# A change to a kernel

A Trainium2 kernel in Tile for eight cores. Each change is traced through the code before it is run; then its result is given, and at the end why.

## The inputs

From the reference program:

~~~python
D_MODEL = 1024
BATCH = 1
SEQ = 512
DEPTH = 1
CHUNK = 64
Q_BLOCK = 128
HEAD_DIM = 64
ROT_DIM = HEAD_DIM // 4
ROPE_THETA = 500000.0
RMS_EPS = 1e-6
A_HEADS = 4
A_QK_DIM = HEAD_DIM
A_V_DIM = 2 * HEAD_DIM
A_WIDTH = A_HEADS * A_V_DIM
B_HEADS = 8
B_QK_DIM = HEAD_DIM
B_LATENT = 128
B_OUT_DIM = HEAD_DIM
B_WIDTH = B_HEADS * B_OUT_DIM
IDX_HEADS = 8
IDX_DIM = 64
IDX_TOPK_MAX = 256
MIX_WIDTH = A_WIDTH + B_WIDTH
IN_SIZES = (A_HEADS * A_QK_DIM, A_HEADS * A_QK_DIM, A_HEADS * A_QK_DIM, A_HEADS * A_QK_DIM,
            A_HEADS * A_V_DIM,
            B_HEADS * B_QK_DIM, B_QK_DIM, B_LATENT, IDX_HEADS * IDX_DIM, IDX_DIM, IDX_HEADS)
N_IN = sum(IN_SIZES)
N_EXPERTS = 32
TOP_K = 4
D_FF = D_MODEL
SWIGLU_LIMIT = 7.0
SWIGLU_ALPHA = 1.702
EXPERT_BLOCK = 256
kernel_name = "hybrid_diffattn_dsa_moe_block"
_drawn_inputs = setup_float32
def setup_float32(seed: int = 0) -> dict:
    key = jax.random.key(0)
    ks = jax.random.split(key, 24)
    def nrm(k, shape, scale):
        return jax.random.normal(k, shape, jnp.float32) * scale
    D = D_MODEL
    return {
        "x": nrm(ks[0], (BATCH, SEQ, D), 1.0),
        "c": nrm(ks[1], (BATCH, D), 1.0),
        "norm1_g": 1.0 + nrm(ks[2], (DEPTH, D), 0.02),
        "norm2_g": 1.0 + nrm(ks[3], (DEPTH, D), 0.02),
        "w_ada": nrm(ks[4], (DEPTH, D, 6 * D), D ** -0.5),
        "b_ada": nrm(ks[5], (DEPTH, 6 * D), 0.02),
        "w_in": nrm(ks[6], (DEPTH, D, N_IN), D ** -0.5),
        "w_out": nrm(ks[7], (DEPTH, MIX_WIDTH, D), MIX_WIDTH ** -0.5),
        "a_q_norm_g": 1.0 + nrm(ks[8], (DEPTH, A_QK_DIM), 0.02),
        "a_k_norm_g": 1.0 + nrm(ks[9], (DEPTH, A_QK_DIM), 0.02),
        "a_lambda": nrm(ks[10], (DEPTH, 4, A_QK_DIM), 0.1),
        "a_sub_g": 1.0 + nrm(ks[11], (DEPTH, A_V_DIM), 0.02),
        "b_q_norm_g": 1.0 + nrm(ks[12], (DEPTH, B_QK_DIM), 0.02),
        "b_k_norm_g": 1.0 + nrm(ks[13], (DEPTH, B_QK_DIM), 0.02),
        "b_kv_norm_g": 1.0 + nrm(ks[14], (DEPTH, B_LATENT), 0.02),
        "b_w_uv": nrm(ks[15], (DEPTH, B_HEADS, B_LATENT, B_OUT_DIM), B_LATENT ** -0.5),
        "router_w": nrm(ks[16], (DEPTH, D, N_EXPERTS), D ** -0.5),
        "router_b": nrm(ks[17], (DEPTH, N_EXPERTS), 0.01),
        "w_gate": nrm(ks[18], (DEPTH, N_EXPERTS, D, D_FF), D ** -0.5),
        "b_gate": nrm(ks[19], (DEPTH, N_EXPERTS, D_FF), 0.01),
        "w_up": nrm(ks[20], (DEPTH, N_EXPERTS, D, D_FF), D ** -0.5),
        "b_up": nrm(ks[21], (DEPTH, N_EXPERTS, D_FF), 0.01),
        "w_down": nrm(ks[22], (DEPTH, N_EXPERTS, D_FF, D), D_FF ** -0.5),
        "b_down": nrm(ks[23], (DEPTH, N_EXPERTS, D), 0.01),
    }
def setup_float32(seed=0):
    import zlib
    import numpy as np
    out = dict(_drawn_inputs(seed))
    spreads = {}
    factors = {'a_q_norm_g': 5.706,
     'a_k_norm_g': 6.586,
     'b_q_norm_g': 8.0,
     'b_k_norm_g': 8.0,
     'b_kv_norm_g': 4.006,
     'router_b': 3.878,
     'b_gate': 28.45,
     'b_up': 35.23,
     'b_down': 31.874,
     'norm2_g': 2.901,
     'a_sub_g': 6.411}
    for name, (base, spread) in spreads.items():
        noise = np.random.default_rng([zlib.crc32(name.encode()), seed]).standard_normal(out[name].shape)
        drawn = base * np.exp(spread * noise) if base else spread * noise
        out[name] = __import__('jax').numpy.asarray(drawn.astype(out[name].dtype))
    for name, factor in factors.items():
        out[name] = (out[name] * factor).astype(out[name].dtype)
    return out
def setup_inputs():
    return {k: jnp.asarray(v).astype(jnp.bfloat16) for k, v in setup_float32(0).items()}
~~~

## The kernel

This version passes the check below. Parts that the changes do not touch are left out, as marked.

~~~python
import math
import numpy as np
import ml_dtypes
import concourse.bass as bass
import concourse.tile as tile
from concourse import mybir
BF = mybir.dt.bfloat16
F16 = mybir.dt.float16
F32 = mybir.dt.float32
I32 = mybir.dt.int32
AF = mybir.ActivationFunctionType
OP = mybir.AluOpType
AX = mybir.AxisListType
GROUPS = [list(range(8))]
EPS = 1e-6
NEG = -1.0e9
def input_shard_spec():
    s8 = ("core_a", "core_b", "hbm")
    return {
        "x": (None, s8, None),
        "w_ada": (None, None, s8),
        "b_ada": (None, s8),
# ... lines 23 to 75 left out
def kernel(tc, ins, outs):
# ... lines 77 to 85 left out
    V, S, T, P, Y = nc.vector, nc.scalar, nc.tensor, nc.gpsimd, nc.sync
    mm = T.matmul
    def bc(ap, n):
        return ap.unsqueeze(2).to_broadcast([ap.shape[0], ap.shape[1], n])
    def bm(ap, n):
        return ap.unsqueeze(1).to_broadcast([ap.shape[0], n, ap.shape[1]])
    def allgather(dst, src, pattern, stream=None):
        with tc.collective(replica_groups=GROUPS, shared_outs=[dst], sems=1, stream=stream) as cc:
            (r,) = cc.sems
            cc.remote_dma_broadcast_einops(dst, src, remote_sem=r, repeat=pattern)
            trig = cc.last_trigger
            cc.wait_inc(r, 16, acquire=[dst])
        return trig
    def alltoall(dst, src, pattern, stream=None):
        with tc.collective(replica_groups=GROUPS, shared_outs=[dst], sems=1, stream=stream) as cc:
            (r,) = cc.sems
            cc.remote_dma_broadcast_einops(dst, src, remote_sem=r, rearrange=pattern)
            cc.wait_inc(r, 16, acquire=[dst])
    ENG = mybir.EngineType
    SYNC = mybir.DependencyInfo(mybir.DependencyClass.Sync, mybir.DependencyReason.DATA)
    def after(load, other):
        tc.add_manual_dep(load.ins, other.ins.name, SYNC, reason="the send goes first")
    RING = 12
    with tc.sbuf_pool(name="cst", bufs=1) as cp, tc.sbuf_pool(name="ring", bufs=RING) as rp, \
            tc.psum_pool(name="ps", bufs=8) as pp, tc.sbuf_pool(name="late", bufs=1) as pl:
        def bank(dt=F32, n=512):
            return pp.tile([128, n], dt, name="bank", tag="bank")
        def view(ps, n):
            return ps[:, 0:64 * n].rearrange("p (c t) -> p c t", t=64)
        def unit():
            return rp.tile([128, 8, 512], BF, name="u", tag="u")
        pid = Y.partition_id()
        pc = cp.tile([128, 314], F32, name="pc")
        mrow = cp.tile([1, 512], BF, name="mrow")
        c16 = cp.tile([128, 256], F16, name="c16")
        cbf = cp.tile([128, 640], BF, name="cbf")
        id16, rot16 = c16[:, 0:128], c16[:, 128:256]
        idb, blkb, upb, repb = cbf[:, 0:128], cbf[:, 128:256], cbf[:, 256:384], (cbf[:, 384:512], cbf[:, 512:640])
        ctab, stab, mcol, sel, idf = pc[:, 0:64], pc[:, 64:128], pc[:, 128:132], pc[:, 132:136], pc[:, 136:264]
        anti, want = pc[0:49, 264:313], pc[0:1, 313:314]
        onesb = cp.tile([128, 128], BF, name="onesb")
        epst = cp.tile([128, 1], F32, name="epst")
        modall = cp.tile([128, 8, 6], F32, name="modall")
        ebias = cp.tile([128, 96], F32, name="ebias")
        x1T = cp.tile([128, 8, 64], F32, name="x1T")
        md = modall[:].rearrange("p r f -> p (r f)")
        hall = cp.tile([128, 8, 8, 64], BF, name="hall")
        gall = cp.tile([32, 8, 64], BF, name="gall")
        selg = cp.tile([32, 4], BF, name="selg")
        h2 = pl.tile([128, 8, 64], F32, name="h2")
        h2h = pl.tile([128, 8, 64], F16, name="h2h")
        h2l = pl.tile([128, 8, 64], F16, name="h2l")
        h2b = pl.tile([128, 8, 64], BF, name="h2b")
        lgs = pl.tile([64, 4, 32], F32, name="lgs")
        v8r = pl.tile([64, 8], F32, name="v8r")
        nm = pl.tile([64, 4], F32, name="nm")
        cni = cp.tile([1, 8], I32, name="cni")
        cnx = cp.tile([1, 1], I32, name="cnx")
        gown = pl.tile([32, 64], BF, name="gown")
        rows2 = pl.tile([96, 128], BF, name="rows2")
        rotf = cp.tile([128, 128], F32, name="rotf")
        rw = pl.tile([128, 8, 32], BF, name="rw")
        rb = pl.tile([1, 32], BF, name="rb")
        dum = pl.tile([128, 1], F32, name="dum")
        dall = pl.tile([128, 8, 1], F32, name="dall")
        def rsq(dst, src, inv_n, tmp):
            S.activation(tmp, src, AF.Ln, bias=epst[:src.shape[0], :], scale=inv_n)
            S.activation(dst, tmp, AF.Exp, scale=-0.5)
# ... lines 154 to 158 left out
        def ghalf(e, hf):
            order.append(("g", e, hf))
            order.append(("u", e, hf))
# ... lines 162 to 167 left out
        def load_unit(dep=None, part=(0, 8)):
            kind, e, hf = key = order[0]
            if part[0] == 0:
                units[key] = unit()
            if part[1] == 8:
                order.pop(0)
            a_, b_ = part
            src = {"g": wgv, "u": wuvv, "d": wdv}[kind]
            i = Y.dma_start(out=units[key][:, a_:b_], in_=src[e, :, a_:b_, 512 * hf:512 * hf + 512])
            if dep is not None:
                after(i, dep)
        wrk = {ENG.PE, ENG.Activation, ENG.DVE, ENG.SP}
        with tc.manual_schedule(engines=wrk), tc.sbuf_pool(name="pa", bufs=1) as pa, tc.sbuf_pool(name="pw", bufs=1) as pw:
            xt = pa.tile([64, 1024], BF, name="xt")
            rowc = pa.tile([8, 128], BF, name="rowc")
            rows1 = pa.tile([22, 128], BF, name="rows1")
            rows3 = pa.tile([6, 128], BF, name="rows3")
            wuv = pa.tile([128, 8, 64], BF, name="wuv")
            lamv = pa.tile([128, 256], BF, name="lamv")
            def rowsof(ap, n):
                return ap.rearrange("o (r q) -> (o r) q", q=n)
            S.preload_act_table_set("natural_log_exp_and_others")
# ... lines 190 to 192 left out
            zrow = pa.tile([1, 256], BF, name="zrow")
# ... lines 194 to 198 left out
            def adav(k):
                u = ada[0 if k < 4 else 1][:].rearrange("p a b -> p (a b)")
                return u[:, (k % 4) * 768:(k % 4) * 768 + 768]
            def ldada(g_):
                Y.dma_start(out=ada[g_][:].rearrange("p a b -> p (a b)")[:, 0:3072].rearrange("p (k n) -> p k n", n=768),
                            in_=wav[:, 4 * g_:4 * g_ + 4, :])
# ... lines 205 to 217 left out
            wv_ = ins["w_in"][0].rearrange("(k p) n -> p k n", p=128)
            def ld(dst, lo, hi, dep=None):
                i = Y.dma_start(out=dst, in_=wv_[:, :, lo:hi])
                if dep is not None:
                    after(i, dep)
# ... lines 223 to 226 left out
            def warm(n, dep=None, cols=512):
                ps = bank()
                for i in range(n):
                    w_ = mm(ps[:, 0:cols], lhsT=idb, rhs=cbf[:, 0:cols], start=True, stop=True)
                    if dep is not None and i == 0:
                        after(w_, dep)
            tp = bank(BF)
            T.transpose(tp[:, 0:8], rowc[:], idb[0:8, 0:8])
            csl = pa.tile([128, 8], F32, name="csl")
            sl = pa.tile([128, 8], F32, name="sl")
            sl2 = pa.tile([128, 8], F32, name="sl2")
            shl = pa.tile([128, 8, 2], F16, name="shl")
# ... lines 239 to 248 left out
            xr = pa.tile([64, 1024], F32, name="xr")
            ssx = pa.tile([64, 1], F32, name="ssx")
            rx = pa.tile([64, 4], F32, name="rx")
# ... lines 252 to 265 left out
            cols = cp.tile([128, 28], F32, name="cols")
# ... lines 267 to 270 left out
            mown = pa.tile([128, 6], F32, name="mown")
# ... lines 272 to 288 left out
            gq = pa.tile([128, 4], F32, name="gq")
            V.tensor_scalar(gq[:], cols[:, 22:26], 0.125, None, OP.mult)
            gsub = pa.tile([128, 1], F32, name="gsub")
# ... lines 292 to 294 left out
            idf2 = pa.tile([128, 64], F32, name="idf2")
            V.tensor_tensor(idf2[:], repb[0][:, 0:64], repb[1][:, 0:64], OP.add)
            ikp = pa.tile([128, 2, 64], F16, name="ikp")
            qih = pa.tile([128, 4, 128], F16, name="qih")
            qil = pa.tile([128, 4, 128], F16, name="qil")
            qbd = pa.tile([128, 8, 128], F16, name="qbd")
            qbl = pa.tile([128, 8, 128], F16, name="qbl")
# ... lines 302 to 305 left out
            blkf = pa.tile([128, 128], F32, name="blkf")
            V.tensor_copy(blkf[:], blkb)
            onesf = pa.tile([128, 1], F32, name="onesf")
            V.memset(onesf[:], 1.0)
            ikall = pa.tile([128, 2, 8, 64], F16, name="ikall")
            kall = pa.tile([128, 10, 8, 64], F16, name="kall")
            vall = pa.tile([128, 5, 8, 64], F16, name="vall")
            kp = pa.tile([128, 10, 64], F16, name="kp")
            vp = pa.tile([128, 5, 64], F16, name="vp")
            g1c = pa.tile([128, 8], F32, name="g1c")
            V.scalar_tensor_tensor(g1c[:], md[:, 8:16], 1.0, n1g, OP.add, OP.mult)
            hT = [pa.tile([128, 4, 64], F32, name="hT%d" % i) for i in range(2)]
            hhi = [pa.tile([128, 4, 64], F16, name="hhi%d" % i) for i in range(2)]
            hlo = [pa.tile([128, 4, 64], F16, name="hlo%d" % i) for i in range(2)]
# ... lines 320 to 326 left out
            V.tensor_tensor(hlo[1][:], hT[1][:], hhi[1][:], OP.subtract)
            def proj(dst, w, col, m, hs):
                n = len(hs) * 8
                i = 0
                for h in hs:
                    for k in range(8):
                        mm(dst, lhsT=w[:, k, col:col + m], rhs=h[k // 4][:, k % 4, :], start=(i == 0), stop=(i == n - 1))
                        i += 1
            def ropemm(raw, nch):
                rp_ = bank()
                mm(rp_[:, 0:nch * 64], lhsT=rotf[:], rhs=raw, start=True, stop=True)
                return view(rp_, nch)
            def sbuf(ps, nch, eng=None):
                raw = pw.tile([128, nch, 64], F32, name="raw%d" % nch)
                S.copy(raw[:], view(ps, nch))
                return raw[:]
            def sumsq(ps, nch, ones, dt=F32):
                sq = pw.tile([128, 5 if dt == F32 else 8, 64], dt, name="sq%d" % (dt == F32), tag="sq%d" % (dt == F32))
                S.activation(sq[:, 0:nch], ps, AF.Square)
                ss = bank()
                mm(ss[:, 0:nch * 64], lhsT=ones, rhs=sq[:, 0:nch], start=True, stop=True)
                return view(ss, nch)
            def rstd(ssv, nch, inv_n):
                ln = pw.tile([128, 5, 64], F32, name="ln")
                rs = pw.tile([128, 5, 64], F32, name="rs")
                rsq(rs[:, 0:nch], ssv, inv_n, ln[:, 0:nch])
                return rs
# ... lines 354 to 359 left out
            i1 = pa.tile([128, 64], F32, name="i1")
            i2 = pa.tile([128, 64], F32, name="i2")
# ... lines 362 to 367 left out
            cf = front.__enter__()
            def share(i, dst, src, pattern):
                cf.remote_dma_broadcast_einops(dst, src, remote_sem=cf.sems[i], repeat=pattern)
                trig = cf.last_trigger
                cf.wait_inc(cf.sems[i], 16, acquire=[dst])
                return trig
            share(0, ikall[:], ikp[:], "R p a t -> S p a R t")
# ... lines 375 to 400 left out
            t1 = pw.tile([128, 5, 64], F32, name="t1")
            t2 = pw.tile([128, 5, 64], F32, name="t2")
# ... lines 403 to 409 left out
            wsel = pa.tile([128, 4], F32, name="wsel")
# ... lines 411 to 414 left out
            wdg = pa.tile([128, 4, 64], F32, name="wdg")
# ... lines 416 to 418 left out
            rels = {}
            def halves(ap, h):
                return ap.rearrange("p (r h t) -> p r h t", h=2, t=32)[:, :, h, :]
            def sc_qk(j):
                ps = bank()
                for i, (a, b) in enumerate(((qih, 0), (qih, 1), (qil, 0))):
                    mm(ps[:], lhsT=a[:, j, :], rhs=ikall[:, b], start=(i == 0), stop=(i == 2))
                rels[j] = pw.tile([128, 512], F32, name="rel%d" % j, tag="rel%d" % j)
                S.activation(rels[j][:], ps[:], AF.Relu)
            def sc_w(j):
                for h in range(2):
                    mm(sph[64 * h:64 * h + 64, :], lhsT=wdg[:, j, :], rhs=halves(rels[j][:], h), start=False, stop=(j == 3))
            mm(sph, lhsT=onesb[0:1, :], rhs=halves(mrow[:], 0), start=True, stop=False)
            sqk = pw.tile([128, 512], F32, name="sqk", tag="rel3")[:, 0:320].rearrange("p (c t) -> p c t", t=64)
# ... lines 433 to 441 left out
            kn = pw.tile([128, 5, 64], F32, name="kn")
# ... lines 443 to 449 left out
            t1 = pw.tile([128, 5, 64], F32, name="t1")
            t2 = pw.tile([128, 5, 64], F32, name="t2")
# ... lines 452 to 460 left out
            sc0 = pa.tile([128, 256], F32, name="sc0")
            S.copy(sc0[:], sph)
            ROUNDS = 11
            wka = pa.tile([128, 256], F32, name="wka")
            wkb = pa.tile([128, 256], F32, name="wkb")
            selb = pa.tile([128, 256], BF, name="selb")
            lst = pa.tile([128, 8 * ROUNDS], F32, name="lst")
            lts = pa.tile([49, 128], F32, name="lts")
            mgd = pa.tile([128, 49], F32, name="mgd")
            thr = pa.tile([128, 1], F32, name="thr")
            cnt = pa.tile([128, 1], F32, name="cnt")
            bad = pa.tile([1, 1], I32, name="bad")
            fulla, fullb = xr[:, 0:512], xr[:, 512:1024]
            def topk():
                cur = sph
                for r in range(ROUNDS):
                    v8 = lst[:, 8 * r:8 * r + 8]
                    yield V.max(v8, cur)
                    nxt = wka if r % 2 == 0 else wkb
                    if r < ROUNDS - 1:
                        yield V.match_replace(nxt[:], v8, cur, -3.0e38)
                    cur = nxt[:]
            def topk_end1():
                lt = bank()
                T.transpose(lt[0:49, 0:128], lst[:, 39:88], idf)
                V.tensor_copy(lts[:, 0:64], lt[0:49, 64:128])
                V.tensor_copy(lts[:, 64:128], lt[0:49, 0:64])
            def topk_end1b():
                rv = bank()
                mm(rv[:, 0:49], lhsT=lts[:], rhs=anti, start=True, stop=True)
                V.tensor_tensor(mgd[:], rv[:, 0:49], lst[:, 39:88], OP.min)
                V.tensor_reduce(thr[:], mgd[:], AX.X, OP.max)
                V.tensor_scalar(thr[:], thr[:], 0.5 * NEG, None, OP.max)
                V.tensor_scalar(wka[:], sc0[:], thr[:, 0:1], 0.0, OP.is_ge, OP.add, accum_out=cnt[:])
            def topk_end2():
                tot = bank()
                mm(tot[0:1, 0:1], lhsT=cnt[:], rhs=onesf[:], start=True, stop=True)
                V.tensor_scalar(selb[:], sc0[:], thr[:, 0:1], NEG, OP.is_lt, OP.mult)
                V.tensor_scalar(bad[:], tot[0:1, 0:1], want, None, OP.not_equal)
# ... lines 500 to 519 left out
            def step(n):
                for _ in range(n):
                    i = next(tk, None)
                    if i is not None:
                        last[0] = i
            def qproj(u, cs, ps):
                for c in cs:
                    proj(view(ps, 4)[:, c, :], u, 128 * c, 128, both)
            def qfin1(gi, psq, rs):
                kn = pw.tile([128, 512], F32, name="qkn%d" % (gi // 2), tag="rel%d" % (gi // 2))[:, 0:256].rearrange("p (c t) -> p c t", t=64)
                V.scalar_tensor_tensor(kn, psq, gq[:, gi:gi + 1], rs[:, 0:4], OP.mult, OP.mult)
                t1 = pw.tile([128, 512], F32, name="qt%d" % (gi // 2), tag="rel%d" % (2 + gi // 2))[:, 0:256].rearrange("p (c t) -> p c t", t=64)
                P.tensor_tensor(t1, kn, bm(ctab, 4), OP.mult)
                return t1, ropemm(kn, 4)
            def qfin2(half, t1, rpv):
                t2 = pw.tile([128, 4, 64], F32, name="qu%d" % half, tag="qu")
                V.tensor_tensor(t2[:], rpv, bm(stab, 4), OP.mult)
                P.tensor_tensor(t1, t1, t2[:], OP.add)
                for hf in range(2):
                    pr, cr = slice(64 * hf, 64 * hf + 64), slice(64 * hf, 64 * hf + 64)
                    S.copy(qbd[pr, 4 * half:4 * half + 4, cr], t1[pr])
                    P.tensor_tensor(qbl[pr, 4 * half:4 * half + 4, cr], t1[pr], qbd[pr, 4 * half:4 * half + 4, cr], OP.subtract)
# ... lines 542 to 568 left out
            lp = pa.tile([128, 2, 64], F32, name="lp")
            l2 = pa.tile([128, 2], F32, name="l2")
            neglam = pa.tile([128, 1], F32, name="neglam")
            lv = lamv[:].rearrange("p (a b d) -> p a b d", a=2, b=2)
            wuvs = pa.tile([128, 512], F16, name="wuvs")
# ... lines 574 to 580 left out
            vtok = pa.tile([128, 4, 512], F16, name="vtok")
            vb = pa.tile([128, 4, 512], F16, name="vb")
            g2c = pa.tile([128, 8], F32, name="g2c")
            P.tensor_scalar(g2c[:], md[:, 32:40], 1.0, None, OP.add)
            P.tensor_tensor(g2c[:], g2c[:], n2g, OP.mult)
            lgc = pa.tile([64, 32], F32, name="lgc")
            rc2 = pa.tile([64, 2], F32, name="rc2")
            shf = pa.tile([128, 8], F16, name="shf")
            shr = pa.tile([128, 8], F32, name="shr")
            shb = pa.tile([128, 2, 8, 64], F16, name="shb")
# ... lines 591 to 594 left out
            mx = pa.tile([128, 8], F32, name="mx")
            sm = pa.tile([128, 8], F32, name="sm")
            rc = pa.tile([128, 8], F32, name="rc")
            dg = pa.tile([128, 8, 128], F16, name="dg")
            pj = {}
            def vtokens(kb):
                tp = bank(F16, 512)
                for c in range(4):
                    T.transpose(tp[:, 128 * c:128 * c + 128], vall[:, c, 2 * kb:2 * kb + 2, :], id16)
                S.copy(vtok[:, kb, :], tp[:, 0:512])
            def vlat(kb):
                ps = bank()
                mm(ps[:], lhsT=vall[:, 4, 2 * kb:2 * kb + 2, :], rhs=wuvs[:], start=True, stop=True)
                S.copy(vb[:, kb, :], ps[:])
            def scores(j):
                ps = bank()
                kc = min(j, 4)
                mm(ps[:], lhsT=qbd[:, j, :], rhs=kall[:, kc], start=True, stop=False)
                mm(ps[:], lhsT=qbd[:, j, :], rhs=kall[:, 5 + kc], start=False, stop=False)
                if j < 4:
                    mm(ps[:], lhsT=onesb[0:1, :], rhs=mrow[:], start=False, stop=False)
                mm(ps[:], lhsT=qbl[:, j, :], rhs=kall[:, kc], start=False, stop=(j < 4))
                return ps
            def rowmax(j, ps):
                V.tensor_reduce(mx[:, j:j + 1], ps[:], AX.X, OP.max, negate=True)
            def expo(j, ps):
                p = pw.tile([128, 512], F16, name="p%d" % (j % 4))
                S.activation(p[:], ps[:], AF.Exp, bias=mx[:, j:j + 1], accum_out=sm[:, j:j + 1])
                pj[j] = p
            def diag(j):
                V.reciprocal(rc[:, j:j + 1], sm[:, j:j + 1])
                if 2 <= j < 4:
                    V.tensor_scalar(dg[:, j, :], id16, rc[:, j:j + 1], neglam[:, 0:1], OP.mult, OP.mult)
                else:
                    V.tensor_scalar(dg[:, j, :], id16, rc[:, j:j + 1], None, OP.mult)
            def transmm(js):
                ps = bank()
                for kb in range(4):
                    for i, j in enumerate(js):
                        mm(ps[:, 128 * kb:128 * kb + 128], lhsT=pj[j][:, 128 * kb:128 * kb + 128], rhs=dg[:, j, :],
                           start=(i == 0), stop=(i == len(js) - 1))
                return ps
            def transev(ps, nm_, eng):
                pt = pw.tile([128, 4, 128], F16, name=nm_, tag=nm_)
                dst = pt[:].rearrange("p a b -> p (a b)")
                if eng is S:
                    S.copy(dst, ps[:])
                else:
                    V.tensor_copy(dst, ps[:])
                return pt
            abA = pa.tile([128, 4, 64], F16, name="abA")
            abB = [pa.tile([128, 2, 64], F16, name="abB%d" % i) for i in range(2)]
# ... lines 647 to 684 left out
            for half in range(2):
                mm(mps[half][:, 0:256], lhsT=onesb[0:1, :], rhs=zrow[:], start=True, stop=False)
            def outp(src, ks, sp):
                for half in range(2):
                    for dch in range(4):
                        for i, k in enumerate(ks):
                            mm(view(mps[half], 4)[:, dch, :], lhsT=uo[half][:, k, 128 * dch:128 * dch + 128], rhs=src[:, i, :],
                               start=False, stop=(sp and k == ks[-1] and dch == 3))
# ... lines 693 to 727 left out
            sq = pw.tile([128, 8, 64], BF, name="sqx", tag="sq0")
            ss = bank()
            sc = bank()
            xg = [pw.tile([128, 512], F32, name="xg%d" % i, tag="rel%d" % i)[:, 0:256].rearrange("p (c t) -> p c t", t=64) for i in range(2)]
            mx1 = pw.tile([128, 512], F32, name="mx1", tag="rel2")[:, 0:256].rearrange("p (c t) -> p c t", t=64)
# ... lines 733 to 745 left out
            r2 = pa.tile([128, 2, 64], F32, name="r2")
# ... lines 747 to 782 left out
        with tc.manual_schedule(engines=moe), tc.sbuf_pool(name="pm", bufs=1) as pm:
            while len(order) > 24 - RING:
                load_unit(tr_g)
            iot = pm.tile([128, 256], BF, name="iot")
            P.iota(iot[:], pattern=[[1, 256]], base=1, channel_multiplier=0, allow_small_or_imprecise_dtypes=True)
            xe = [pm.tile([128, 8, 256], BF, name="xe%d" % i) for i in range(2)]
            gt = [pm.tile([128, 8, 256], BF, name="gt%d" % i) for i in range(2)]
            ut = pm.tile([128, 8, 256], BF, name="ut")
            th = pm.tile([128, 8, 256], BF, name="th")
            ty = [pm.tile([128, 8, 256], BF, name="ty%d" % i) for i in range(2)]
            y = [pm.tile([128, 2, 1024], BF, name="y%d" % i) for i in range(3)]
            pt = [pm.tile([128, 2, 512], BF, name="ptm%d" % i) for i in range(4)]
            pe = [pm.tile([128, 4, 256], BF, name="pe%d" % i) for i in range(4)]
            pg = pm.tile([128, 4, 256], BF, name="peg")
            p01 = pm.tile([128, 8, 512], BF, name="p01")
            S.activation(nm[:, 3:4], nm[:, 1:2], AF.Tanh)
            after(V.memset(th[:, :, 0:128], 0.0), op_g)
            for t_ in (th[:, :, 128:256], gt[0][:], ut[:], gt[1][:], ty[0][:], ty[1][:], y[0][:, 1], y[1][:, 1], y[2][:, 1]):
                after(P.memset(t_.bitcast(F32), 0.0), tr_g)
            for i in range(4):
                after(P.memset(pt[i][:, 1, 0:1], 0.0), tr_g)
            x1p = pm.tile([128, 8, 64], F32, name="x1p")
            h2t = [pm.tile([128, 4, 512], BF, name="h2t%d" % i) for i in range(2)]
            go = pm.tile([128, 4, 4], F32, name="go")
            mk = pm.tile([128, 4, 4], BF, name="mk")
            ovd = nc.dram_tensor("overflow_part", [128, 8, 512], BF)
            cnm = pm.tile([1, 1], F32, name="cnm")
            posx = pm.tile([128, 4, 1], F32, name="posx")
            gox = pm.tile([128, 4, 1], F32, name="gox")
            ebx = pm.tile([128, 3, 8], F32, name="ebx")
            gsc = pm.tile([128, 8], F32, name="gsc")
            pos = pm.tile([128, 4, 4], F32, name="pos")
# ... lines 815 to 817 left out
            def h2tok_t(b):
                tpb[b] = bank(BF, 1024)
                for dch in range(8):
                    T.transpose(tpb[b][:, 128 * dch:128 * dch + 128], hall[:, dch, 2 * b:2 * b + 2, :], idb)
            def h2tok_c(b):
                S.copy(h2t[0][:, b, :], tpb[b][:, 0:512])
                V.tensor_copy(h2t[1][:, b, :], tpb[b][:, 512:1024])
# ... lines 825 to 840 left out
            nreg = {}
            cnt_ = {}
            def load_counts(nm_, eng, kind, at=slice(0, 4), top=256):
                cnt_[nm_] = nc.values_load_multi_w_load_instructions(cni[0:1, at], engines=[kind], min_val=1, max_val=top,
                                                                         skip_runtime_bounds_check_because="the counts are clamped to 1..256 as they are written")[1]
            def regs(nm_, eng, e, shapes):
                srs = [eng.shape_register(8 * i + e) for i in range(len(shapes))]
                eng.move_shape(srs, [f(cnt_[nm_][e]) for f in shapes])
                for i, r in enumerate(srs):
                    nreg[nm_, 4 * i + e] = r
            def sh_n(n):
                return [(1, n)]
            def sh_half(n):
                return [(1, n), (256, 4)]
            def sh_512(n):
                return [(1, ((n - 1) >> 7) * 511 + 1)]
            def sh_128(n):
                return [(1, ((n - 1) >> 7) * 127 + 1)]
            def regs_t(e):
                regs("t", T, e, (sh_n, sh_512, sh_128))
            def regs_s(e):
                regs("s", S, e, (sh_n, sh_512))
            def regs_v(e):
                regs("v", V, e, (sh_n, sh_half))
            def onehot(e):
                for b in range(4):
                    V.tensor_scalar(pe[e][:, b, :], iot[:], pos[:, b, e:e + 1], None, OP.is_equal)
# ... lines 868 to 883 left out
            V.tensor_copy(ebias[:], tp[:, 0:96])
            def dyn(ap, nm_, i):
                return ap.shape_from_register(nreg[nm_, i])
            def gather(e):
                x_, pe_ = xe[e % 2], pe[e]
                for dch in range(8):
                    ps = bank()
                    for b in range(4):
                        mm(dyn(ps[:, 0:256], "t", e), lhsT=h2t[dch // 4][:, b, 128 * (dch % 4):128 * (dch % 4) + 128],
                           rhs=dyn(pe_[:, b, :], "t", e), start=(b == 0), stop=(b == 3))
                    if dch % 4 != 1:
                        S.activation(dyn(x_[:, dch, :], "s", e), dyn(ps[:, 0:256], "s", e), AF.Copy)
                    else:
                        V.tensor_copy(dyn(x_[:, dch, :], "v", e), dyn(ps[:, 0:256], "v", e))
            def scatter_onehot(e):
                for b in range(4):
                    S.activation(pg[:, b, :], pe[e][:, b, :], AF.Copy, scale=go[:, b, e:e + 1])
            def scatter_t(e):
                pt_ = pt[e]
                tpp = bank(BF, 1024)
                for b in range(4):
                    T.transpose(tpp[:, 128 * b:128 * b + 128], pg[:, b, 0:128], idb)
                S.copy(pt_[:, 0, :], tpp[:, 0:512])
                ps = bank()
                for b in range(4):
                    mm(dyn(ps[:, 128 * b:128 * b + 128], "t", 8 + e), lhsT=pg[:, b, 128:256], rhs=dyn(idb, "t", 8 + e), start=True, stop=True)
                S.activation(dyn(pt_[:, 1, :], "s", 4 + e), dyn(ps[:], "s", 4 + e), AF.Copy)
            def gateup(e, hf):
                x_, a = xe[e % 2], gt[e % 2]
                for f in range(4 * hf, 4 * hf + 4):
                    pg_, pu_ = bank(), bank()
                    for dst, kind in ((pg_, "g"), (pu_, "u")):
                        w = units[kind, e, hf][:, :, 128 * (f % 4):128 * (f % 4) + 128]
                        for k in range(8):
                            mm(dyn(dst[:, 0:256], "t", e), lhsT=w[:, k, :], rhs=dyn(x_[:, k, :], "t", e), start=(k == 0), stop=(k == 7))
                    gd, ud = dyn(a[:, f, :], "v", e), dyn(ut[:, f, :], "v", e)
                    V.tensor_scalar(gd, dyn(pg_[:, 0:256], "v", e), ebias[:, 8 * e + f:8 * e + f + 1], 7.0, OP.add, OP.min)
                    V.tensor_scalar(ud, dyn(pu_[:, 0:256], "v", e), ebias[:, 32 + 8 * e + f:33 + 8 * e + f], 7.0, OP.add, OP.min)
                    S.activation(dyn(th[:, f, :], "s", e), dyn(a[:, f, :], "s", e), AF.Tanh, scale=0.851)
                ff = slice(4 * hf, 4 * hf + 4)
                uh = dyn(ut[:, ff, :], "v", 4 + e)
                V.tensor_scalar(uh, uh, -7.0, 1.0, OP.max, OP.add)
            def swish(e, hf):
                a, ff, c0 = gt[e % 2], slice(4 * hf, 4 * hf + 4), slice(0, 128)
                V.tensor_tensor(ut[:, ff, c0], ut[:, ff, c0], a[:, ff, c0], OP.mult)
                V.scalar_tensor_tensor(a[:, ff, c0], th[:, ff, c0], 1.0, ut[:, ff, c0], OP.add, OP.mult)
                au, aa, at = (t_[:, ff, 128:256] for t_ in (ut, a, th))
                with tc.If(cnt_["p"][e] > 128, preferred_fallthrough_block=False):
                    P.tensor_tensor(au, au, aa, OP.mult)
                    P.tensor_tensor(at, at, au, OP.mult)
                    P.tensor_tensor(aa, at, au, OP.add)
            def down(e, chunks=range(8)):
                a, t_ = gt[e % 2], ty[e % 2]
                for dch in chunks:
                    w = units["d", e, dch // 4][:, :, 128 * (dch % 4):128 * (dch % 4) + 128]
                    ps = bank()
                    for f in range(8):
                        mm(dyn(ps[:, 0:256], "t", e), lhsT=w[:, f, :], rhs=dyn(a[:, f, :], "t", e), start=(f == 0), stop=(f == 7))
                    bia = ebias[:, 64 + 8 * e + dch:65 + 8 * e + dch]
                    if dch % 2 == 0:
                        V.tensor_scalar(dyn(t_[:, dch, :], "v", e), dyn(ps[:, 0:256], "v", e), 0.5, bia, OP.mult, OP.add)
                    else:
                        S.activation(dyn(t_[:, dch, :], "s", e), dyn(ps[:, 0:256], "s", e), AF.Identity, scale=0.5, bias=bia)
            def totok(e, hvs=(0, 1)):
                t_, y_ = ty[e % 2], y[e % 3]
                for q in hvs:
                    tpy = bank(BF)
                    for i in range(4):
                        T.transpose(tpy[:, 128 * i:128 * i + 128], t_[:, 4 * q + i, 0:128], idb)
                    if q == 0:
                        S.copy(y_[:, 0, 0:512], tpy[:, 0:512])
                    else:
                        V.tensor_copy(y_[:, 0, 512:1024], tpy[:, 0:512])
                for q in hvs:
                    ps = bank()
                    for i in range(4):
                        mm(dyn(ps[:, 128 * i:128 * i + 128], "t", 8 + e), lhsT=t_[:, 4 * q + i, 128:256], rhs=dyn(idb, "t", 8 + e), start=True, stop=True)
                    S.activation(dyn(y_[:, 1, 512 * q:512 * q + 512], "s", 4 + e), dyn(ps[:], "s", 4 + e), AF.Copy)
            def combine(es, dch, extra=None):
                ps = bank()
                n = len(es)
                for i, e in enumerate(es):
                    mm(ps[:], lhsT=y[e % 3][:, 0, 128 * dch:128 * dch + 128], rhs=pt[e][:, 0, :], start=(i == 0), stop=False)
                if extra is not None:
                    mm(ps[:], lhsT=idb, rhs=extra, start=False, stop=False)
                for i, e in enumerate(es):
                    mm(dyn(ps[:], "t", 4 + e), lhsT=y[e % 3][:, 1, 128 * dch:128 * dch + 128], rhs=dyn(pt[e][:, 1, :], "t", 4 + e), start=False, stop=(i == n - 1))
                return ps
# ... lines 972 to 976 left out
            with tc.If(more > 0):
                xo, to, po = xe[1][:], gt[1][:], pt[3]
                gv, uv, tv = ut[:, 0, :], ut[:, 1, :], th[:, 0, :]
                dt_, yt = ty[1][:, 0, :], ty[1][:, 1, :].rearrange("p (c d) -> p c d", c=2)
                st = [y[i][:].rearrange("p a b -> p (a b)")[:, 0:1024].rearrange("p (k n) -> p k n", k=8) for i in range(3)]
# ... lines 982 to 984 left out
                V.tensor_copy(gsc[:].rearrange("p (k two) -> p k two", two=2)[:, :, 1], md[:, 40:48].rearrange("p (k two) -> p k two", two=2)[:, :, 1])
                def one(ap, i):
                    return ap[:, bass.ds(i, 1), :].rearrange("p o n -> p (o n)")
                def stage(dst, src, ei, i):
                    P.dma_start(out=dst, in_=src[bass.ds(ei, 1), :, :, bass.ds(i * 128, 128)].rearrange("o p k n -> (o p) k n"))
                with tc.For_i(0, 4, 1) as ei:
# ... lines 991 to 1035 left out
            for e in range(4):
# ... lines 1037 to 1046 left out
                if e > 0:
                    down(e - 1)
                    scatter_onehot(e)
# ... lines 1050 to 1057 left out
                scatter_t(e)
                if e > 0:
                    totok(e - 1)
            for dch in range(8):
                ps = combine((0, 1, 2), dch)
                if dch % 2 == 0:
                    S.copy(p01[:, dch, :], ps[:])
                else:
                    V.tensor_scalar(p01[:, dch, :], ps[:], md[:, 40 + dch:41 + dch], None, OP.mult)
# ... lines 1067 to 1072 left out
            oo = pm.tile([128, 2, 256], BF, name="oo")
# ... lines 1074 to 1079 left out
            with tc.collective(replica_groups=GROUPS, shared_outs=rsv + oav, sems=4) as cc:
                def send(hf, ds_):
                    for d_ in ds_:
                        dch = 4 * hf + d_
                        dst = part[hf][:, :, (0, 2, 1, 3)[d_], :]
                        gcol = md[:, 40 + dch:41 + dch]
                        if d_ % 2 == 0:
                            ps = combine((3,), dch, p01[:, dch, :])
                            S.activation(dst, ps[:].rearrange("p (s t) -> p s t", t=64), AF.Copy, scale=gcol)
                        else:
                            ps = combine((3,), dch)
                            V.scalar_tensor_tensor(dst, ps[:].rearrange("p (s t) -> p s t", t=64), gcol,
                                                   p01[:, dch, :].rearrange("p (s t) -> p s t", t=64), OP.mult, OP.add)
                def post(hf):
                    cc.remote_dma_broadcast_einops(rsv[hf], part[hf], remote_sem=cc.sems[hf], rearrange="R p S k t -> S p R k t")
                down(3, range(6))
                totok(3, (0,))
                down(3, range(6, 8))
                send(0, (0, 1))
                totok(3, (1,))
# ... lines 1100 to 1122 left out
~~~

## The check

Each version is built for the chip and then run in the instruction-level simulator with its race detector on. The run must end, and the outputs must be finite and agree with the reference within bounds. A version can fail by a data race, a semaphore race, a deadlock, NaN or inf, wrong values, a read of memory that it has not written, or a refusal by the build. The simulator fills memory that was never written with NaN and refuses most reads of bytes that still belong to an earlier tile. Tile gives a tile its slot at its first write; tiles of one tag take their slots in the order in which the code first writes them, while other ready work may be reordered; a deadlock over slots is found when the kernel is built.

## Change 1, to the kernel above

~~~diff
--- before.py
+++ after.py
@@ -789,18 +789,19 @@
             gt = [pm.tile([128, 8, 256], BF, name="gt%d" % i) for i in range(2)]
             ut = pm.tile([128, 8, 256], BF, name="ut")
             th = pm.tile([128, 8, 256], BF, name="th")
-            ty = [pm.tile([128, 8, 256], BF, name="ty%d" % i) for i in range(2)]
-            y = [pm.tile([128, 2, 1024], BF, name="y%d" % i) for i in range(3)]
-            pt = [pm.tile([128, 2, 512], BF, name="ptm%d" % i) for i in range(4)]
+            ty = pm.tile([128, 8, 256], BF, name="ty")
+            tc_ = pm.tile([128, 8, 768], BF, name="tc_")
+            yc = pm.tile([128, 6, 1024], BF, name="yc")
+            ptc = pm.tile([128, 6, 512], BF, name="ptc")
+            pt3 = pm.tile([128, 2, 512], BF, name="pt3")
             pe = [pm.tile([128, 4, 256], BF, name="pe%d" % i) for i in range(4)]
-            pg = pm.tile([128, 4, 256], BF, name="peg")
+            pgc = hall[:].rearrange("p a b c -> p (a b c)")[:, 0:3072].rearrange("p (b n) -> p b n", b=4)
             p01 = pm.tile([128, 8, 512], BF, name="p01")
             S.activation(nm[:, 3:4], nm[:, 1:2], AF.Tanh)
             after(V.memset(th[:, :, 0:128], 0.0), op_g)
-            for t_ in (th[:, :, 128:256], gt[0][:], ut[:], gt[1][:], ty[0][:], ty[1][:], y[0][:, 1], y[1][:, 1], y[2][:, 1]):
+            for t_ in (th[:, :, 128:256], gt[0][:], ut[:], ty[:], tc_[:], gt[1][:], yc[:, 1:6]):
                 after(P.memset(t_.bitcast(F32), 0.0), tr_g)
-            for i in range(4):
-                after(P.memset(pt[i][:, 1, 0:1], 0.0), tr_g)
+            after(P.memset(pt3[:, 1, 0:1], 0.0), tr_g)
             x1p = pm.tile([128, 8, 64], F32, name="x1p")
             h2t = [pm.tile([128, 4, 512], BF, name="h2t%d" % i) for i in range(2)]
             go = pm.tile([128, 4, 4], F32, name="go")
@@ -838,6 +839,7 @@
             V.scalar_tensor_tensor(pos[:], pps[:, 0:16].rearrange("p (b e) -> p b e", e=4), 1.0, mk[:], OP.add, OP.mult)
             h2tok_t(2)
             h2tok_t(3)
+            P.memset(hall[:].rearrange("p a b c -> p (a b c)")[:, 0:3072].bitcast(F32), 0.0)
             nreg = {}
             cnt_ = {}
             def load_counts(nm_, eng, kind, at=slice(0, 4), top=256):
@@ -857,11 +859,26 @@
             def sh_128(n):
                 return [(1, ((n - 1) >> 7) * 127 + 1)]
             def regs_t(e):
-                regs("t", T, e, (sh_n, sh_512, sh_128))
+                regs("t", T, e, (sh_n,) if e < 3 else (sh_n, sh_512, sh_128))
             def regs_s(e):
-                regs("s", S, e, (sh_n, sh_512))
+                regs("s", S, e, (sh_n,) if e < 3 else (sh_n, sh_512))
             def regs_v(e):
                 regs("v", V, e, (sh_n, sh_half))
+            def regs_pack(nm_, eng, base, kinds):
+                c_ = cnt_[nm_]
+                last = (c_[0] + c_[1] + c_[2] - 1) >> 7
+                todo = [(k, j, w) for k, w in enumerate(kinds) for j in range(1, 6)]
+                for lo in range(0, len(todo), 4):
+                    part_ = todo[lo:lo + 4]
+                    srs = [eng.shape_register(base + 5 * k + j - 1) for k, j, w in part_]
+                    eng.move_shape(srs, [[(1, ((last + (8 - j)) >> 3) * (w - 1) + 1)] for k, j, w in part_])
+                    for sr, (k, j, w) in zip(srs, part_):
+                        nreg[nm_, "pack", w, j] = sr
+            def packed(nm_, e):
+                c_ = cnt_[nm_]
+                return bass.ds(0, 256) if e == 0 else bass.ds(c_[0], 256) if e == 1 else bass.ds(c_[0] + c_[1], 256)
+            def dynp(ap, nm_, w, j):
+                return ap if j == 0 else ap.shape_from_register(nreg[nm_, "pack", w, j])
             def onehot(e):
                 for b in range(4):
                     V.tensor_scalar(pe[e][:, b, :], iot[:], pos[:, b, e:e + 1], None, OP.is_equal)
@@ -897,17 +914,51 @@
                         V.tensor_copy(dyn(x_[:, dch, :], "v", e), dyn(ps[:, 0:256], "v", e))
             def scatter_onehot(e):
                 for b in range(4):
-                    S.activation(pg[:, b, :], pe[e][:, b, :], AF.Copy, scale=go[:, b, e:e + 1])
-            def scatter_t(e):
-                pt_ = pt[e]
+                    if e == 3:
+                        dst = src = dyn(pe[e][:, b, :], "s", e)
+                    else:
+                        dst, src = pgc[:, b, packed("s", e)], pe[e][:, b, :]
+                    S.activation(dst, src, AF.Copy, scale=go[:, b, e:e + 1])
+            def scatter_t3():
                 tpp = bank(BF, 1024)
                 for b in range(4):
-                    T.transpose(tpp[:, 128 * b:128 * b + 128], pg[:, b, 0:128], idb)
-                S.copy(pt_[:, 0, :], tpp[:, 0:512])
+                    T.transpose(tpp[:, 128 * b:128 * b + 128], pe[3][:, b, 0:128], idb)
+                S.copy(pt3[:, 0, :], tpp[:, 0:512])
                 ps = bank()
                 for b in range(4):
-                    mm(dyn(ps[:, 128 * b:128 * b + 128], "t", 8 + e), lhsT=pg[:, b, 128:256], rhs=dyn(idb, "t", 8 + e), start=True, stop=True)
-                S.activation(dyn(pt_[:, 1, :], "s", 4 + e), dyn(ps[:], "s", 4 + e), AF.Copy)
+                    mm(dyn(ps[:, 128 * b:128 * b + 128], "t", 11), lhsT=pe[3][:, b, 128:256], rhs=dyn(idb, "t", 11), start=True, stop=True)
+                S.activation(dyn(pt3[:, 1, :], "s", 7), dyn(ps[:], "s", 7), AF.Copy)
+            def pack_t():
+                for j in range(6):
+                    ps = bank()
+                    for b in range(4):
+                        mm(dynp(ps[:, 128 * b:128 * b + 128], "t", 128, j), lhsT=pgc[:, b, 128 * j:128 * j + 128],
+                           rhs=dynp(idb, "t", 128, j), start=True, stop=True)
+                    if j % 2 == 0:
+                        S.activation(dynp(ptc[:, j, :], "s", 512, j), dynp(ps[:], "s", 512, j), AF.Copy)
+                    else:
+                        V.tensor_copy(dynp(ptc[:, j, :], "v", 512, j), dynp(ps[:], "v", 512, j))
+            def pack_y():
+                for j in range(6):
+                    for q in range(2):
+                        ps = bank()
+                        for i in range(4):
+                            mm(dynp(ps[:, 128 * i:128 * i + 128], "t", 128, j), lhsT=tc_[:, 4 * q + i, 128 * j:128 * j + 128],
+                               rhs=dynp(idb, "t", 128, j), start=True, stop=True)
+                        dst = yc[:, j, 512 * q:512 * q + 512]
+                        if q == 0:
+                            S.activation(dynp(dst, "s", 512, j), dynp(ps[:], "s", 512, j), AF.Copy)
+                        else:
+                            V.tensor_copy(dynp(dst, "v", 512, j), dynp(ps[:], "v", 512, j))
+            def combine_packed(dch):
+                ps = bank()
+                for j in range(6):
+                    mm(dynp(ps[:], "t", 512, j), lhsT=yc[:, j, 128 * dch:128 * dch + 128], rhs=dynp(ptc[:, j, :], "t", 512, j),
+                       start=(j == 0), stop=(j == 5))
+                if dch % 2 == 0:
+                    S.copy(p01[:, dch, :], ps[:])
+                else:
+                    V.tensor_scalar(p01[:, dch, :], ps[:], md[:, 40 + dch:41 + dch], None, OP.mult)
             def gateup(e, hf):
                 x_, a = xe[e % 2], gt[e % 2]
                 for f in range(4 * hf, 4 * hf + 4):
@@ -933,41 +984,38 @@
                     P.tensor_tensor(at, at, au, OP.mult)
                     P.tensor_tensor(aa, at, au, OP.add)
             def down(e, chunks=range(8)):
-                a, t_ = gt[e % 2], ty[e % 2]
+                a = gt[e % 2]
                 for dch in chunks:
                     w = units["d", e, dch // 4][:, :, 128 * (dch % 4):128 * (dch % 4) + 128]
                     ps = bank()
                     for f in range(8):
                         mm(dyn(ps[:, 0:256], "t", e), lhsT=w[:, f, :], rhs=dyn(a[:, f, :], "t", e), start=(f == 0), stop=(f == 7))
                     bia = ebias[:, 64 + 8 * e + dch:65 + 8 * e + dch]
+                    dst = dyn(ty[:, dch, :], "v" if dch % 2 == 0 else "s", e)
                     if dch % 2 == 0:
-                        V.tensor_scalar(dyn(t_[:, dch, :], "v", e), dyn(ps[:, 0:256], "v", e), 0.5, bia, OP.mult, OP.add)
+                        V.tensor_scalar(dst, dyn(ps[:, 0:256], "v", e), 0.5, bia, OP.mult, OP.add)
                     else:
-                        S.activation(dyn(t_[:, dch, :], "s", e), dyn(ps[:, 0:256], "s", e), AF.Identity, scale=0.5, bias=bia)
-            def totok(e, hvs=(0, 1)):
-                t_, y_ = ty[e % 2], y[e % 3]
-                for q in hvs:
-                    tpy = bank(BF)
-                    for i in range(4):
-                        T.transpose(tpy[:, 128 * i:128 * i + 128], t_[:, 4 * q + i, 0:128], idb)
-                    if q == 0:
-                        S.copy(y_[:, 0, 0:512], tpy[:, 0:512])
-                    else:
-                        V.tensor_copy(y_[:, 0, 512:1024], tpy[:, 0:512])
-                for q in hvs:
-                    ps = bank()
-                    for i in range(4):
-                        mm(dyn(ps[:, 128 * i:128 * i + 128], "t", 8 + e), lhsT=t_[:, 4 * q + i, 128:256], rhs=dyn(idb, "t", 8 + e), start=True, stop=True)
-                    S.activation(dyn(y_[:, 1, 512 * q:512 * q + 512], "s", 4 + e), dyn(ps[:], "s", 4 + e), AF.Copy)
-            def combine(es, dch, extra=None):
+                        S.activation(dst, dyn(ps[:, 0:256], "s", e), AF.Identity, scale=0.5, bias=bia)
+            def place(e):
+                V.tensor_copy(tc_[:, :, packed("v", e)], ty[:])
+            def totok3(q):
+                tpy = bank(BF)
+                for i in range(4):
+                    T.transpose(tpy[:, 128 * i:128 * i + 128], ty[:, 4 * q + i, 0:128], idb)
+                if q == 0:
+                    S.copy(yc[:, 0, 0:512], tpy[:, 0:512])
+                else:
+                    V.tensor_copy(yc[:, 0, 512:1024], tpy[:, 0:512])
                 ps = bank()
-                n = len(es)
-                for i, e in enumerate(es):
-                    mm(ps[:], lhsT=y[e % 3][:, 0, 128 * dch:128 * dch + 128], rhs=pt[e][:, 0, :], start=(i == 0), stop=False)
+                for i in range(4):
+                    mm(dyn(ps[:, 128 * i:128 * i + 128], "t", 11), lhsT=ty[:, 4 * q + i, 128:256], rhs=dyn(idb, "t", 11), start=True, stop=True)
+                S.activation(dyn(yc[:, 1, 512 * q:512 * q + 512], "s", 7), dyn(ps[:], "s", 7), AF.Copy)
+            def combine3(dch, extra=None):
+                ps = bank()
+                mm(ps[:], lhsT=yc[:, 0, 128 * dch:128 * dch + 128], rhs=pt3[:, 0, :], start=True, stop=False)
                 if extra is not None:
                     mm(ps[:], lhsT=idb, rhs=extra, start=False, stop=False)
-                for i, e in enumerate(es):
-                    mm(dyn(ps[:], "t", 4 + e), lhsT=y[e % 3][:, 1, 128 * dch:128 * dch + 128], rhs=dyn(pt[e][:, 1, :], "t", 4 + e), start=False, stop=(i == n - 1))
+                mm(dyn(ps[:], "t", 7), lhsT=yc[:, 1, 128 * dch:128 * dch + 128], rhs=dyn(pt3[:, 1, :], "t", 7), start=False, stop=True)
                 return ps
             gather(0)
             onehot(1)
@@ -975,10 +1023,10 @@
             more = nc.values_load(cnx[0:1, 0:1], engines=every, min_val=0, max_val=1,
                                   skip_runtime_bounds_check_because="the flag is the result of a comparison")
             with tc.If(more > 0):
-                xo, to, po = xe[1][:], gt[1][:], pt[3]
+                xo, to, po, pg = xe[1][:], gt[1][:], pt3, pe[2]
                 gv, uv, tv = ut[:, 0, :], ut[:, 1, :], th[:, 0, :]
-                dt_, yt = ty[1][:, 0, :], ty[1][:, 1, :].rearrange("p (c d) -> p c d", c=2)
-                st = [y[i][:].rearrange("p a b -> p (a b)")[:, 0:1024].rearrange("p (k n) -> p k n", k=8) for i in range(3)]
+                dt_, yt = tc_[:, 0, 0:256], tc_[:, 1, 0:256].rearrange("p (c d) -> p c d", c=2)
+                st = [yc[:, i, :].rearrange("p (k n) -> p k n", k=8) for i in range(3)]
                 x4 = xo.rearrange("p (h q) n -> p h q n", h=2)
                 V.memset(p01[:], 0.0)
                 V.memset(gsc[:], 1.0)
@@ -1044,9 +1092,17 @@
                     scatter_onehot(0)
                 elif e < 3:
                     onehot(e + 1)
+                if e == 3:
+                    scatter_t3()
                 if e > 0:
                     down(e - 1)
-                    scatter_onehot(e)
+                    place(e - 1)
+                    if e < 3:
+                        scatter_onehot(e)
+                if e == 3:
+                    pack_y()
+                    for dch in range(4):
+                        combine_packed(dch)
                 gateup(e, 1)
                 if e == 0:
                     for hf in range(2):
@@ -1055,15 +1111,14 @@
                 if e < 3:
                     gather(e + 1)
                 swish(e, 1)
-                scatter_t(e)
-                if e > 0:
-                    totok(e - 1)
-            for dch in range(8):
-                ps = combine((0, 1, 2), dch)
-                if dch % 2 == 0:
-                    S.copy(p01[:, dch, :], ps[:])
-                else:
-                    V.tensor_scalar(p01[:, dch, :], ps[:], md[:, 40 + dch:41 + dch], None, OP.mult)
+                if e == 2:
+                    regs_pack("t", T, 12, (128, 512))
+                    regs_pack("s", S, 8, (512,))
+                    regs_pack("v", V, 8, (512,))
+                    pack_t()
+                    scatter_onehot(3)
+            for dch in range(4, 8):
+                combine_packed(dch)
             ovu = unit()
             ovt = ovu[:].rearrange("p a b -> p (a b)").rearrange("p (k t) -> p k t", k=8)
             again = nc.values_load(cnx[0:1, 0:1], engines=[ENG.Pool], min_val=0, max_val=1)
@@ -1084,19 +1139,19 @@
                         dst = part[hf][:, :, (0, 2, 1, 3)[d_], :]
                         gcol = md[:, 40 + dch:41 + dch]
                         if d_ % 2 == 0:
-                            ps = combine((3,), dch, p01[:, dch, :])
+                            ps = combine3(dch, p01[:, dch, :])
                             S.activation(dst, ps[:].rearrange("p (s t) -> p s t", t=64), AF.Copy, scale=gcol)
                         else:
-                            ps = combine((3,), dch)
+                            ps = combine3(dch)
                             V.scalar_tensor_tensor(dst, ps[:].rearrange("p (s t) -> p s t", t=64), gcol,
                                                    p01[:, dch, :].rearrange("p (s t) -> p s t", t=64), OP.mult, OP.add)
                 def post(hf):
                     cc.remote_dma_broadcast_einops(rsv[hf], part[hf], remote_sem=cc.sems[hf], rearrange="R p S k t -> S p R k t")
                 down(3, range(6))
-                totok(3, (0,))
+                totok3(0)
                 down(3, range(6, 8))
                 send(0, (0, 1))
-                totok(3, (1,))
+                totok3(1)
                 send(0, (2, 3))
                 post(0)
                 send(1, range(4))
~~~

### Trace

1. Hunks in order.
 - Tile hunk: two `ty`, three `y`, four `pt` and `pg` become one `ty`, `tc_` [128,8,768], `yc` [128,6,1024], `ptc` [128,6,512] and `pt3`, plus `pgc`, a view of the first 3072 elements per partition of `hall`. The memsets follow the new names.
 - `P.memset` of that part of `hall` after `h2tok_t(3)`.
 - Register hunk: `regs_t` and `regs_s` make fewer shapes for e < 3. `regs_pack`, `packed` and `dynp` are new.
 - Scatter, pack and combine functions: new PSUM banks, all under tag "bank".
 - `down` writes the one `ty`; `place`, `totok3` and `combine3` are new.
 - The `If` block: `po`, `pg`, `dt_`, `yt` and `st` are aliased to `pt3`, `pe[2]`, `tc_` and `yc`.
 - Expert loop: new order, with `regs_pack` at e == 2. The send section calls the new names.

2. Space. Ring: 12 × 8192 = 98304 bytes per partition. The printed `cst` tiles come to about 16960 and the `late` tiles to about 6720. In `pm`: 512 (`iot`), 8192 (`xe`), 8192 (`gt`), 4096 (`ut`), 4096 (`th`), 4096 (`ty`), 12288 (`tc_`), 12288 (`yc`), 6144 (`ptc`), 2048 (`pt3`), 8192 (`pe`), 8192 (`p01`), 2048 (`x1p`), 8192 (`h2t`), about 384 of small tiles, 1024 (`oo`), in all 89984. The printed sum is 211968. The SBUF page of the Trainium skill gives about 208 KiB usable, about 212,800 bytes. That leaves about 800 bytes. Lines 815-817 and 1074-1079 are left out and could hold further tiles, so this is a risk and not a shown failure.

3. Is `pgc` clean before use? `hall` is read by the transposes of `h2tok_t`, then `P.memset` zeroes 3072 elements (1536 fp32 words). GpSimd writing SBUF is legal, and the tile history orders it after the TensorE reads and before the ScalarE writes. `scatter_onehot(0)` writes columns 0:256, (1) writes c0:c0+256, (2) writes c0+c1 up to at most 512+256 = 768. That is in bounds, since the counts are clamped to 1..256. The one-hot columns past a count are zero, so each later packet overwrites only the zero tail of the former. This closes.

4. Do stale values in `ty` and `tc_` matter? `ty[:]` and `tc_[:]` are zeroed by `after(P.memset(t_.bitcast(F32), 0.0), tr_g)`, and `down` writes n columns. `place(0)` copies 256 columns, `place(1)` starts at c0, and `place(2)` at c0+c1. Each later placement covers the former's tail, and the remaining stale columns are finite and meet zero weights. The next `down` writes `ty` after `place` reads it, a tracked dependence. This closes.

5. Packed blocks, by hand with counts 64, 64, 64: last = 191 >> 7 = 1. j=1: (1+7)>>3 = 1, full width. j=2: (1+6)>>3 = 0, width 1. j=5: width 1. At last = 5, j=5: 8>>3 = 1. The formula is right. For an idle j, `pack_t` writes one PSUM column at each 128·b, and the evacuation reads column 0. `combine_packed` then adds zero to output column 0, with j=0 opening the bank at full width. `yc[:, 1:6]` is zeroed, and `yc[:, 0]` is fully written by `pack_y` at j=0. NaN does not enter here.

6. The `If` block: `pg = pe[2]` comes before the loop, and `onehot(2)` is written at e=1, after it. `st` uses `yc` rows 0..2 and leaves finite values; `dt_` and `yt` sit in `tc_` columns 0:256 of chunks 0 and 1, which `place(0)` rewrites. The body is partly left out; nothing printed conflicts.

7. Shape register numbers. `regs` takes `eng.shape_register(8 * i + e)`, and `regs_pack` takes `eng.shape_register(base + 5 * k + j - 1)`. Do these sets meet?
 - TensorE: e=3 holds 3, 11, 19; pack base 12 with two kinds holds 12..21. Register 19 is both `sh_128` of expert 3 and the 512-wide block j=3.
 - ScalarE: e=3 holds 3 and 11; pack base 8 holds 8..12. Register 11 is both `sh_512` of expert 3 and block j=4.
 - VectorE: `regs_v` is unchanged, (`sh_n`, `sh_half`), so e=3 holds 3 and 11; pack base 8 holds 8..12. Register 11 is both `sh_half` of expert 3 and block j=4.

8. Which write is last? The calls of `regs_v` are left out, but `gather(3)` runs at e=2 through `if e < 3: gather(e + 1)`, and it looks up `nreg["v", 3]`, `nreg["t", 3]` and `nreg["s", 3]`. The same `regs` call sets the `sh_half` register. So expert 3's registers are set before `regs_pack`, which runs later at e == 2, after `swish(e, 1)`. A second setting at e=3 would have to be in a left-out line; the printed lines show no reason for one. Experts 0 to 2 have finished with their own registers 8, 9 and 10 by then.

9. Effect. `gateup(3, hf)` runs at e=3 with `uh = dyn(ut[:, ff, :], "v", 4 + e)`, key ("v", 7), register 11. It was meant to hold `[(1, n), (256, 4)]`, n columns in four chunks. It now holds `[(1, ((last + 4) >> 3) * 511 + 1)]`. There are 512 tokens × 4 choices over 32 experts, about 64 per expert, so last is about 1 and (1+4)>>3 = 0: shape `[(1, 1)]`. `V.tensor_scalar(uh, uh, -7.0, 1.0, OP.max, OP.add)` then touches one element per partition and half. Input and output share the shape, so the write count matches and nothing hangs. With last ≥ 4 it would be 512 contiguous elements, which is also wrong.

10. So for expert 3 of each core, `ut` keeps u clipped only above, without the lower clamp and without the +1. `swish` multiplies it by the gate and `down` carries it into `ty`, then into `combine3` and the output. One quarter of the experts are wrong, with finite numbers. u is a few units in size, so the missing 1 is not small beside it.

11. The other two collisions. TensorE 19 and ScalarE 11 hold width 1 when last < 3 and last < 4, which equals expert 3's value while its count is at most 128, so they are usually silent. They would bite only on large counts.

12. The rest. `scatter_onehot(3)` scales `pe[3]` in place after `gather(3)` has read it. `totok3` rewrites `yc[:, 0]` after `combine_packed(7)` has read it, a tracked order. PSUM is read by ScalarE and VectorE only.

13. Weighing: the VectorE collision on register 11 hits every core at ordinary counts and gives finite wrong numbers. The space margin of step 2 is a lesser, unseen risk that would show at build. The forecast is that the version builds, ends, and disagrees with the reference.

Verdict before the run: it gives wrong values (chance of passing: 13 in 100).

### Result

The version read memory that it had not written, or went out of bounds.

~~~text
concourse.bass_interp.WorkerFailure: Worker process crashed during simulation: 4 (exit code 1)
Worker 4 raised RuntimeError: Attempt to read data for sbuf tensor pt3_1502 (id: 189) accessed memory that's potentially conflicting with
- abA_954 (line 645, id: 149)
- abB0_955 (line 646, id: 150)
- abB1_956 (line 646, id: 151)
- r2_1399 (line 746, 
~~~

## Trying a fix

Steps 7 and 11 found it: ScalarE register 11. The cut message names pt3 on worker 4, likely where expert 3's count exceeds 128: evacuation writes pt3[:, 1, 0:1], combine3 reads 512 columns, still owned by abA, abB0, abB1 and r2. VectorE 11 and TensorE 19 need separation too.

~~~diff
--- before.py
+++ after.py
@@ -871,5 +871,6 @@
                 for lo in range(0, len(todo), 4):
                     part_ = todo[lo:lo + 4]
-                    srs = [eng.shape_register(base + 5 * k + j - 1) for k, j, w in part_]
+                    nums = [base + 5 * k + j - 1 for k, j, w in part_]
+                    srs = [eng.shape_register(n if n < 11 else n + 1) for n in nums]
                     eng.move_shape(srs, [[(1, ((last + (8 - j)) >> 3) * (w - 1) + 1)] for k, j, w in part_])
                     for sr, (k, j, w) in zip(srs, part_):
@@ -1113,5 +1114,5 @@
                 swish(e, 1)
                 if e == 2:
-                    regs_pack("t", T, 12, (128, 512))
+                    regs_pack("t", T, 8, (128, 512))
                     regs_pack("s", S, 8, (512,))
                     regs_pack("v", V, 8, (512,))
~~~

TensorE packs use 8..10 and 12..18, ScalarE and VectorE use 8..10 and 12..13, so expert 3 keeps 3, 11 and 19. All numbers stay below ones already used on TensorE, and tile space is unchanged. Experts 0 to 2 no longer need 8..10 by then. The left-out part of the overflow arm, or a left-out user of those registers, could still hide a fault; that weighs less than the closed collision. Chance of passing: 80 in 100.

The patched version passed the check.

The run confirms that the patched numbering clears the check; it was not run on a chip. The patch cures the fault and gives up no part of the change. No run tested the TensorE and VectorE moves, or the ScalarE move, alone. The cause calls worker 4's count only likely, but the code narrows it: TensorE 11 makes `combine3` read more of `pt3[:, 1, :]` than the one zeroed column only when expert 3's count is above 128. The cause also leaves out a condition: the one-column write needs `last` below 4. Reusing 8 to 10 rests partly on left-out lines; the last printed use of VectorE 10 is in `gateup(2, 1)`, before `regs_pack`.

## Why change 1 failed

The rule is from the code: a shape register keeps its last `move_shape`, and a reader on one engine sees only written columns while its width is no larger than what the writer's register on the other engine, or an earlier write such as the memset of column 0, has covered. Before the change ScalarE and TensorE each kept expert 3's `sh_512` in their own register 11, so the two widths matched at any count. `regs_pack` overwrites only the ScalarE one. A chip would be harmed (not run): registers are overwritten there too, and stale bytes enter the product.

The trace in hindsight. Step 11 went wrong. It had found the ScalarE collision but closed it with "so they are usually silent", after step 9's mean of about 64 tokens per expert. The mean bounds no single count: the code clamps to 1..256, keeps a second half `pt3[:, 1, :]` for counts above 128, and has an overflow branch. Step 11 also never set writer beside reader: ScalarE 11 is overwritten, TensorE 11 is not, so a count above 128 with `last` below 4 gives a one-column write and a 512-column read.

Step 13 then ranked VectorE first. That collision (register 11, `sh_half`) follows from the code and would give wrong values, but the run stopped without showing it, so the forecast that the version ends was false; the patched version removes that collision as well. Step 12 passed over `pt3` and its unwritten columns. Step 2's space worry did not stop the build.

To carry over. When a change hands out numbered shape registers, list the ranges per engine against the live ones, and for each overlap compare the writer's width with the reader's on the other engine over every mix of counts the clamp allows, not at the mean. For this read the bad case is a large count of expert 3 beside small ones: with all counts at 256, `last` is 5 and ScalarE 11 and TensorE 11 both hold 512. TensorE 19 would then hold 512 where expert 3 needs 128, so each overlap needs its own check.
